# A change to a kernel

A Trainium2 kernel in Tile. Each change is traced through the code before it is run; then its result is given, and at the end why.

## The inputs

From the reference program:

~~~python
D_MODEL = 1024
BATCH = 1
SEQ = 256
DEPTH = 4
N_MIXERS = 3
MOBA_HEADS = 8
MOBA_HEAD_DIM = D_MODEL // MOBA_HEADS
MOBA_BLOCK = 256
MOBA_TOPK = 3
MOBA_Q_BLOCK = 64
SCONV_WIDTH = 3
GDN_HEADS = 8
GDN_HEAD_DIM = D_MODEL // GDN_HEADS
GDN_CONV_WIDTH = 4
GDN_CHUNK = 64
FFN_DIM = 2816
FFN_CONV_WIDTH = 3
NORM_EPS = 1e-6
NEG_INF = -1e30
N_MOBA = (DEPTH + 2) // 3
N_SCONV = (DEPTH + 1) // 3
N_GDN = DEPTH // 3
kernel_name = 'hybrid_moba_shortconv_gdn_convffn'
_drawn_inputs = setup_inputs
def setup_inputs(seed: int = 0) -> dict:
    key = jax.random.key(seed)
    ks = jax.random.split(key, 24)
    f32 = jnp.float32
    d = D_MODEL
    def dense(k, shape):
        return jax.random.normal(k, shape, f32) * (shape[-2] ** -0.5)
    def gain(k, shape):
        return 1.0 + 0.02 * jax.random.normal(k, shape, f32)
    def conv(k, shape):
        return jax.random.normal(k, shape, f32) * (shape[-2] ** -0.5)
    dt = jnp.exp(jax.random.uniform(ks[14], (N_GDN, GDN_HEADS), f32, math.log(1e-3), math.log(1e-1)))
    return {
        'x': jax.random.normal(ks[0], (BATCH, SEQ, d), f32),
        'mix_norm': gain(ks[1], (DEPTH, d)),
        'ffn_norm': gain(ks[2], (DEPTH, d)),
        'final_norm': gain(ks[3], (d,)),
        'moba_w_qkv': dense(ks[4], (N_MOBA, d, 3 * d)),
        'moba_w_o': dense(ks[5], (N_MOBA, d, d)),
        'sconv_w_in': dense(ks[6], (N_SCONV, d, 3 * d)),
        'sconv_conv': conv(ks[7], (N_SCONV, SCONV_WIDTH, d)),
        'sconv_w_out': dense(ks[8], (N_SCONV, d, d)),
        'gdn_w_in': dense(ks[9], (N_GDN, d, 4 * d + 2 * GDN_HEADS)),
        'gdn_conv': conv(ks[10], (N_GDN, GDN_CONV_WIDTH, 3 * d)),
        'gdn_a_log': jnp.log(jax.random.uniform(ks[11], (N_GDN, GDN_HEADS), f32, 1.0, 16.0)),
        'gdn_dt_bias': dt + jnp.log(-jnp.expm1(-dt)),
        'gdn_norm': gain(ks[12], (N_GDN, GDN_HEAD_DIM)),
        'gdn_w_o': dense(ks[13], (N_GDN, d, d)),
        'ffn_w_up': dense(ks[15], (DEPTH, d, 2 * FFN_DIM)),
        'ffn_conv': conv(ks[16], (DEPTH, FFN_CONV_WIDTH, 2 * FFN_DIM)),
        'ffn_w_down': dense(ks[17], (DEPTH, FFN_DIM, d)),
    }
def setup_inputs(seed=0):
    import zlib
    import numpy as np
    out = dict(_drawn_inputs(seed))
    spreads = {}
    factors = {}
    for name, (base, spread) in spreads.items():
        noise = np.random.default_rng([zlib.crc32(name.encode()), seed]).standard_normal(out[name].shape)
        drawn = base * np.exp(spread * noise) if base else spread * noise
        out[name] = jnp.asarray(drawn.astype(out[name].dtype))
    for name, factor in factors.items():
        out[name] = (out[name] * factor).astype(out[name].dtype)
    return out
~~~

## The kernel

This version passes the check below. Parts that the changes do not touch are left out, as marked.

~~~python
from contextlib import ExitStack
import numpy as np
import concourse.bass as bass
import concourse.tile as tile
from concourse import mybir
from concourse._compat import with_exitstack
F32 = mybir.dt.float32
F32R = mybir.dt.float32r
AF = mybir.ActivationFunctionType
ALU = mybir.AluOpType
PSUM = bass.MemoryType.PSUM
P = 128
D = 1024
T = 256
DEPTH = 4
KB = D // P
H = 8
FFN = 2816
FB = FFN // P
EPS = 1e-6
CH = 8
CW = CH * P
N_MOBA, N_SCONV, N_GDN = 2, 1, 1
G_H = 4
BLK = 16
NB = 6
GDN_FILL = "q0 q1 q2 q3 q4 q5 q6 q7 v0 z0 v1 v2 v3 z1 z2 z3"
PRIO = (1, 0)
WARM = 5
OUT = [slice(0, 1), slice(1, 3), slice(3, 5), slice(5, 7), slice(7, 8)]
TILE = 0.327
LAG = 1.75
L_HEAD, L_SOFTMAX, L_TURN, L_MIX, L_READY = 3.5, 9.0, 1.0, 2.5, 0.5
L_QK, L_V, L_LEN, L_SYS, L_BLOCKS, L_JOIN, L_XI, L_PM, L_OUT = 6.0, 6.0, 1.0, 0.5, 6.0, 13.0, 1.0, 2.5, 1.0
PV_MIX = 0
PV_FFN = PV_MIX + DEPTH * KB
PV_FIN = PV_FFN + DEPTH * KB
PV_SC = PV_FIN + KB
PV_GC = PV_SC + 3 * KB
PV_FC = PV_GC + 4 * 3 * KB
PV_GN = PV_FC + DEPTH * 3 * 2 * FB
PV_N = PV_GN + 1
C_ID = 0
C_ONE = C_ID + P
C_BASE = C_ONE + P
C_TRI = C_BASE + 3 * P
C_NEG = C_TRI + P
C_BD = C_NEG + P
C_LV = C_BD + P
C_UP = C_LV + P
C_EO = C_UP + P
C_ST = C_EO + 2
C_N = C_ST + 2 * H
def constants():
# ... lines 55 to 71 left out
    return c
def plan(n_k, *cuts):
    return [(g, ks) for groups, cut in cuts for ks in (range(cut), range(cut, n_k)) for g in groups if ks]
PAIRS = [(n, n + 1) for n in range(0, KB, 2)]
PLAN_ALL = plan(KB, (PAIRS, KB))
PLAN_HALVES = plan(KB, (PAIRS, KB // 2))
PLAN_DOWN = plan(FB, (PAIRS[:2], FB - 5), (PAIRS[2:3], FB), ([(KB - 2,), (KB - 1,)], FB))
QK_GROUPS = [(0, 1)] + [(h,) for h in range(2, H)]
class Stream:
    RAW, AHEAD, FINE = 4, 5, 4
    def __init__(self, nc, pool, dram, n):
        self.nc, self.pool, self.dram, self.n = nc, pool, dram, n
        self.raw, self.parts = {}, {}
        self.loaded = self.split = self.piece = 0
        self.at = 0
        self.later = []
    def pieces(self, c):
        n = 2 if c < self.FINE else 1
        return [slice(i * CW // n, (i + 1) * CW // n) for i in range(n)]
    def load_piece(self):
        c = self.loaded
        if c < self.n:
            if self.piece == 0:
                self.raw[c] = self.pool.tile([P, CW], F32, name="wraw", bufs=self.RAW)
# ... lines 96 to 103 left out
    def load(self):
        c = self.loaded
        while self.loaded == c and c < self.n:
            self.load_piece()
    def convert(self):
        c = self.split
        if c < self.n:
# ... lines 111 to 113 left out
            hi = self.pool.tile([P, CW], F32R, name="whi", bufs=self.AHEAD + 1)
            lo = self.pool.tile([P, CW], F32R, name="wlo", bufs=self.AHEAD + 1)
# ... lines 116 to 120 left out
            self.load()
    def take(self, n=1):
        c, o = divmod(self.at, CH)
        if o == 0:
            self.parts.pop(c - 1, None)
            while self.split < min(self.n, c + self.AHEAD):
                self.convert()
        self.at += n
        hi, lo = self.parts[c]
        s = slice(o * P, (o + n) * P)
        return hi[:, s], lo[:, s]
class Weave:
    def __init__(self):
        self.t, self.done, self.steps = 0.0, {}, []
    def set(self, name, lag=0.0):
        self.done[name] = self.t + lag
    def add(self, step):
        self.steps.append([self.t, step])
    def due(self, at):
        return max((self.done.get(n, 1e9) for n in at), default=self.t) if isinstance(at, tuple) else at
    def pump(self):
        while True:
            step = next((s for s in self.steps if self.due(s[0]) <= self.t), None)
            if step is None:
                return
            try:
                cost, wait = next(step[1])
                self.t += cost
                step[0] = wait if isinstance(wait, tuple) else self.t + wait
            except StopIteration:
                self.steps.remove(step)
    def until(self, at):
        while self.due(at) > self.t:
            self.t = min([self.due(at)] + [self.due(s[0]) for s in self.steps])
            assert self.t < 1e9, (at, [s[0] for s in self.steps])
            self.pump()
    def run(self, fill):
        for f in fill:
            if isinstance(f, tuple):
                self.until(f)
            else:
                self.t += f
            self.pump()
        while self.steps:
            self.until(min(self.due(s[0]) for s in self.steps))
            self.pump()
@with_exitstack
def trunk(ctx: ExitStack, tc: tile.TileContext, xT, wstream, pvec, cst, wba, hv, out):
    nc = tc.nc
    V, S, G = nc.vector, nc.scalar, nc.gpsimd
    keep = ctx.enter_context(tc.tile_pool(name="keep", bufs=1))
    wpool = ctx.enter_context(tc.tile_pool(name="wpool", bufs=1))
    psum = ctx.enter_context(tc.tile_pool(name="psum", bufs=1, space=PSUM))
    tmp = ctx.enter_context(tc.tile_pool(name="tmp", bufs=2))
    x = keep.tile([P, KB, T], F32, name="x")
    xht = keep.tile([P, KB, T], F32R, name="xh")
    xlt = keep.tile([P, KB, T], F32R, name="xl")
    xh, xl = [[z[:, k, :] for k in range(KB)] for z in (xht, xlt)]
    pv = keep.tile([P, PV_N], F32, name="pv")
    cs = keep.tile([P, C_N], F32, name="cs")
    xg = []
    half8 = keep.tile([P, 2, 8], F32, name="half8")
    V.memset(half8[:, 0], -0.5)
    V.memset(half8[:, 1], 0.5)
    warm = keep.tile([P, 8], F32, name="warm")
    S.activation(warm, half8[:, 0], AF.Square)
    ws = Stream(nc, wpool, wstream, wstream.shape[0])
    nc.sync.dma_start(out=pv[:, :PV_SC], in_=pvec[:, :PV_SC])
    for k in range(KB):
        nc.sync.dma_start(out=x[:, k], in_=xT[:, k])
        ws.load_piece()
    nc.sync.dma_start(out=cs[:, :C_TRI], in_=cst[:, :C_TRI])
    ws.later = [(pv[:, PV_SC:], pvec[:, PV_SC:]), (cs[:, C_TRI:], cst[:, C_TRI:])]
    class Tensor:
        last = None
        def matmul(self, *a, **k):
            self.last = nc.tensor.matmul(*a, **k)
        def transpose(self, *a, **k):
            self.last = nc.tensor.transpose(*a, **k)
    PE = Tensor()
    idle = keep.tile([P, T], F32, name="idle")
    V.memset(idle, 0.0)
    for _ in range(WARM):
        PE.matmul(psum.tile([P, 512], F32, name="sm", bufs=4)[:, :T], lhsT=idle[:, :P], rhs=idle,
                  start=True, stop=True)
    def after(inst):
        tc.add_manual_dep(inst.ins, PE.last.ins.name, mybir.DependencyInfo(
            mybir.DependencyClass.NoSync, mybir.DependencyReason.SCHED_ONLY), reason="a DMA's latency")
# ... lines 209 to 211 left out
    def bank(tag, bufs=4):
        return psum.tile([P, 512], F32, name=tag, bufs=bufs)
    def col(c):
        return pv[:, c:c + 1]
    sums = []
    def feed(n, gain, square=True):
        xn = x[:, n, :]
        if gain is not None:
            S.activation(xh[n], xn, AF.Copy, scale=col(gain + n))
            V.scalar_tensor_tensor(xl[n], xn, col(gain + n), xh[n].bitcast(F32),
                                   op0=ALU.mult, op1=ALU.subtract)
        if square:
            squares(n, KB - 1 if gain is None else KB)
        if gain is None:
            S.activation(xg[0][:, n, :], xn, AF.Copy, scale=col(PV_FIN + n))
    def squares(n, apart=KB):
        if n == 0:
            sums.clear()
        sq = tmp.tile([P, T], F32, name="sq", bufs=5)
        S.activation(sq, x[:, n, :], AF.Square)
        if 0 < n < apart:
            G.tensor_add(sums[0], sums[0], sq)
        else:
            sums.append(sq)
    wv = Weave()
    ctx.enter_context(tc.manual_schedule(engines={mybir.EngineType.PE}))
    class Norm:
        def steps(self, copy=True):
            wv.done.pop("norm", None)
            if not sums:
                for n in range(KB):
                    squares(n)
            ps = bank("sm")
            for i, sq in enumerate(sums):
                for j in range(2):
                    PE.matmul(ps[:, j:j + 1], lhsT=sq[:, j * P:(j + 1) * P], rhs=ones[:, 0:1],
                              start=(i == 0 and j == 0), stop=(i == len(sums) - 1), skip_group_check=True)
            ms = tmp.tile([P, 2], F32, name="ms")
            V.tensor_scalar(ms, ps[:, 0:2], 1.0 / D, EPS, op0=ALU.mult, op1=ALU.add)
            self.rt = tmp.tile([P, 2], F32, name="rt")
            G.tensor_tensor(self.rt, ms, half8[:, 0, 0:2], op=ALU.pow)
            yield 0.3, 1.5 * LAG
            pb = bank("sm")
            for j in range(2):
                PE.matmul(pb[:, j * P:(j + 1) * P], lhsT=self.rt[:, j:j + 1].to_broadcast([P, P]), rhs=ident,
                          start=True, stop=True)
            self.rb = pb[:, :T]
            if copy:
                self.rb = tmp.tile([P, T], F32, name="rb")
                S.copy(self.rb, pb[:, :T])
            self.rb2 = self.rb.unsqueeze(1).to_broadcast([P, 2, T])
            wv.set("norm")
            yield 0.45, 0
    def product(ps, n, rh, rl):
        for k in range(n):
            wh, wl = ws.take()
            PE.matmul(ps, lhsT=wh, rhs=rh[k], start=(k == 0), stop=False, skip_group_check=True)
            PE.matmul(ps, lhsT=wh, rhs=rl[k], start=False, stop=False, skip_group_check=True)
            PE.matmul(ps, lhsT=wl, rhs=rh[k], start=False, stop=(k == n - 1), skip_group_check=True)
            yield TILE
    def products(pss, ks, n, rh, rl, width=2):
        for k in ks:
            for ps in pss:
                for g in range(width):
                    wh, wl = ws.take()
                    po = ps[:, g * T:(g + 1) * T]
                    first, last = k == 0 and g == 0, k == n - 1
                    PE.matmul(po, lhsT=wh, rhs=rh[k], start=first, stop=False, skip_group_check=True)
                    PE.matmul(po, lhsT=wh, rhs=rl[k], start=False, stop=False, skip_group_check=True)
                    PE.matmul(po, lhsT=wl, rhs=rh[k], start=False, stop=last, skip_group_check=True)
                yield width * TILE
    def pairs(z):
        return z.rearrange("p (g t) -> p g t", g=2)
    def residual(n_k, rh, rl, gain, order, needs=None):
        pss = {}
        for blocks, ks in order:
            n, w = blocks[0], len(blocks)
            if needs:
                yield needs[ks.start]
            if ks.start == 0:
                pss[n] = bank("mm")
            yield from products([pss[n]], ks, n_k, rh, rl, w)
            if ks.stop == n_k:
                xn = x[:, n:n + w, :]
                V.tensor_add(xn, xn, pss.pop(n)[:, :w * T].rearrange("p (g t) -> p g t", g=w))
                for n in blocks:
                    feed(n, gain)
    def split(dst_h, dst_l, src):
        S.copy(dst_h, src)
        V.tensor_sub(dst_l, src, dst_h.bitcast(F32))
    def conv(y, u, taps):
        S.activation(y, u, AF.Copy, scale=col(taps[0]))
        for d, c in enumerate(taps[1:], 1):
            V.scalar_tensor_tensor(y[:, d:], u[:, :T - d], col(c), y[:, d:], op0=ALU.mult, op1=ALU.add)
    def ffn(l, gain):
        base = PV_FC + l * 3 * 2 * FB
        nm = Norm()
        with tc.tile_pool(name=f"ffn{l}", bufs=1) as pool:
            ah = pool.tile([P, FB, T], F32R, name="ah")
            al = pool.tile([P, FB, T], F32R, name="al")
            def gate(j, ps):
                yield 0, ("norm",)
                u = pool.tile([P, 2, T], F32, name="u", bufs=2)
                V.tensor_mul(u, pairs(ps), nm.rb2)
                y = pool.tile([P, 2, T], F32, name="y", bufs=2)
                for g in range(2):
                    conv(y[:, g, :], u[:, g, :],
                         [base + k * 2 * FB + g * FB + j for k in (2, 1, 0)])
                S.activation(y[:, 0, :], y[:, 0, :], AF.Silu)
                a = pool.tile([P, T], F32, name="a", bufs=2)
                V.tensor_mul(a, y[:, 0, :], y[:, 1, :])
                split(ah[:, j, :], al[:, j, :], a)
            def fill():
                for j in range(FB):
                    ps = bank("mm")
                    yield from products([ps], range(KB), KB, xh, xl)
                    if j == 0:
                        wv.add(nm.steps())
                    wv.add(gate(j, ps))
                yield from residual(FB, [ah[:, j, :] for j in range(FB)], [al[:, j, :] for j in range(FB)],
                                    gain, PLAN_DOWN)
            wv.run(fill())
    def moba(gain):
        scale = P ** -0.5
        nm = Norm()
        with tc.tile_pool(name="moba", bufs=1) as pool:
            rq = pool.tile([P, 2, T], F32, name="rq")
            pT = pool.tile([P, H, 3, P], F32, name="pT")
            v = pool.tile([P, 2, D], F32, name="v")
            oh = pool.tile([P, H, T], F32R, name="oh")
            ol = pool.tile([P, H, T], F32R, name="ol")
            rows = (slice(0, P), slice(P, 3 * P))
            def head(h, ps):
                yield 0, ("norm",)
                if h == 0:
                    V.tensor_scalar(rq[:, 0, :], nm.rb, -scale, None, op0=ALU.mult)
                    V.tensor_copy(rq[:, 1, :], nm.rb)
                qk = pool.tile([P, 2, T], F32, name="qk", bufs=2)
                V.tensor_mul(qk, pairs(ps), rq)
                nb = pool.tile([P, 3 * P], F32, name="nb", bufs=2)
                S.mul(nb, cs[:, C_BASE:C_BASE + 3 * P], 2.0 ** -(h + 1))
                yield 0, L_HEAD
                sc = bank("sm")
                PE.matmul(sc[:, :P], lhsT=qk[:, 0, :P], rhs=qk[:, 1, :P], start=True, stop=True)
                PE.matmul(sc[:, P:3 * P], lhsT=qk[:, 0, P:], rhs=qk[:, 1, :], start=True, stop=True)
                p = pool.tile([P, 3 * P], F32, name="p", bufs=2)
                st = pool.tile([P, 6], F32, name="st", bufs=2)
                for i, s in enumerate(rows):
                    V.tensor_tensor_reduce(out=p[:, s], in0=sc[:, s], in1=nb[:, s], scale=1.0, scalar=3e38,
                                           op0=ALU.add, op1=ALU.min, accum_out=st[:, i:i + 1])
                    S.activation(p[:, s], p[:, s], AF.Exp, bias=st[:, i:i + 1], scale=-1.0,
                                 accum_out=st[:, 2 + i:3 + i])
                V.reciprocal(st[:, 4:6], st[:, 2:4])
                for i, s in enumerate(rows):
                    V.tensor_scalar(p[:, s], p[:, s], st[:, 4 + i:5 + i], None, op0=ALU.mult)
                yield 0.65, L_SOFTMAX
                pt = bank("sm")
                for i in range(3):
                    PE.transpose(pt[:, i * P:(i + 1) * P], p[:, i * P:(i + 1) * P], ident)
                S.copy(pT[:, h].rearrange("p a b -> p (a b)"), pt[:, :3 * P])
                wv.set(f"p{h}", L_TURN)
                yield 0.16, 0
            def mix(half, pss):
                for t in range(2):
                    S.activation(v[:, t, half * 512:(half + 1) * 512], pss[t], AF.Copy, scale=nm.rt[:, t:t + 1])
                yield 0, L_MIX
                for h in range(4 * half, 4 * half + 4):
                    yield 0, (f"p{h}",)
                    po = bank("sm")
                    hs = slice(h * P, (h + 1) * P)
                    PE.matmul(po[:, :T], lhsT=v[:, 0, hs], rhs=pT[:, h, 0:2, :], start=True, stop=False)
                    PE.matmul(po[:, P:T], lhsT=v[:, 1, hs], rhs=pT[:, h, 2, :], start=False, stop=True)
                    split(oh[:, h, :], ol[:, h, :], po[:, :T])
                    yield 0.65, 0
                wv.set(f"o{half}", L_READY)
            def fill():
                for n in list(wv.done):
                    if n != "norm":
                        wv.done.pop(n)
                for hs in QK_GROUPS:
                    pss = [bank("mm") for _ in hs]
                    yield from products(pss, range(KB), KB, xh, xl)
                    if hs[0] == 0:
                        wv.add(nm.steps())
                    for h, ps in zip(hs, pss):
                        wv.add(head(h, ps))
                for half in range(2):
                    pss = [bank("mm") for _ in range(2)]
                    for k in range(KB):
                        wh, wl = ws.take(4)
                        for t in range(2):
                            th, tl = xh[k][:, t * P:(t + 1) * P], xl[k][:, t * P:(t + 1) * P]
                            PE.matmul(pss[t], lhsT=th, rhs=wh, start=(k == 0), stop=False)
                            PE.matmul(pss[t], lhsT=tl, rhs=wh, start=False, stop=False)
                            PE.matmul(pss[t], lhsT=th, rhs=wl, start=False, stop=(k == KB - 1))
                        yield 4 * TILE
                    wv.add(mix(half, pss))
                yield from residual(H, [oh[:, h, :] for h in range(H)], [ol[:, h, :] for h in range(H)], gain,
                                    PLAN_HALVES, {0: ("o0",), KB // 2: ("o1",)})
            wv.run(fill())
    def sconv(gain):
        nm = Norm()
        with tc.tile_pool(name="sconv", bufs=1) as pool:
            r2 = pool.tile([P, T], F32, name="r2")
            yh = pool.tile([P, KB, T], F32R, name="yh")
            yl = pool.tile([P, KB, T], F32R, name="yl")
            def gate(j, pcx, pb):
                yield 0, ("norm",)
                if j == 0:
                    V.tensor_mul(r2, nm.rb, nm.rb)
                c = pool.tile([P, T], F32, name="c", bufs=2)
                V.tensor_mul(c, pcx[:, :T], r2)
                V.tensor_mul(c, c, pcx[:, T:])
                y = pool.tile([P, T], F32, name="y", bufs=2)
                conv(y, c, [PV_SC + k * KB + j for k in (2, 1, 0)])
                V.tensor_mul(y, y, nm.rb)
                V.tensor_mul(y, y, pb[:, :T])
                split(yh[:, j, :], yl[:, j, :], y)
            def fill():
                for j in range(KB):
                    pcx, pb = bank("mm"), bank("mm")
                    yield from products([pcx], range(KB), KB, xh, xl)
                    if j == 0:
                        wv.add(nm.steps())
                    yield from product(pb[:, :T], KB, xh, xl)
                    wv.add(gate(j, pcx, pb))
                yield from residual(KB, [yh[:, j, :] for j in range(KB)], [yl[:, j, :] for j in range(KB)], gain,
                                    PLAN_ALL)
            wv.run(fill())
    def gdn(gain):
        nm = Norm()
        NS = 2 * G_H
        with tc.tile_pool(name="gdn", bufs=1) as pool, \
                tc.tile_pool(name="gdn_dram", bufs=2, space=bass.MemoryType.DRAM) as dram:
            wb = pool.tile([P, KB, 2 * H], F32, name="wb")
            hp = pool.tile([P, 2 * H], F32, name="hp")
            nc.sync.dma_start(out=wb, in_=wba)
            nc.sync.dma_start(out=hp, in_=hv)
            ws2 = pool.tile([P, KB, 4 * H], F32R, name="ws2")
            S.copy(ws2[:, :, :2 * H], wb)
            V.tensor_sub(ws2[:, :, 2 * H:], wb, ws2[:, :, :2 * H].bitcast(F32))
            bt = pool.tile([P, 2, H], F32, name="bt")
            g = pool.tile([P, 2, H], F32, name="g")
            gc = pool.tile([P, 3, H], F32, name="gc")
            dl = pool.tile([P, H], F32, name="dl")
            eg = pool.tile([P, H], F32, name="eg")
            neg = pool.tile([P, H], F32, name="neg")
            yh, yl = {}, {}
            def big(dt=F32):
                return pool.tile([P, NS, P], dt, name="big", bufs=NB)
            def taps(q, h):
                return [PV_GC + k * 3 * KB + q * KB + h for k in (3, 2, 1, 0)]
            def gates():
                e = pool.tile([P, 2, H], F32, name="e")
                ea = pool.tile([P, H], F32, name="ea")
                pg = bank("sm")
                for k in range(KB):
                    PE.matmul(pg[:4 * H, :T], lhsT=ws2[:, k, :], rhs=xh[k], start=(k == 0), stop=False)
                    PE.matmul(pg[:4 * H, :T], lhsT=ws2[:, k, :], rhs=xl[k], start=False, stop=(k == KB - 1))
                yield 1.75, ("norm",)
                gs = pool.tile([4 * H, T], F32, name="gs")
                S.copy(gs, pg[:4 * H, :T])
                yield 0, LAG
                pba = bank("sm")
                for t in range(2):
                    PE.matmul(pba[:, t * 16:(t + 1) * 16], lhsT=gs[:, t * P:(t + 1) * P],
                              rhs=cs[:4 * H, C_ST:C_ST + 2 * H], start=True, stop=True)
                for t in range(2):
                    V.tensor_scalar(bt[:, t, :], pba[:, t * 16:t * 16 + H], nm.rt[:, t:t + 1], None, op0=ALU.mult)
                    V.scalar_tensor_tensor(g[:, t, :], pba[:, t * 16 + H:t * 16 + 16], nm.rt[:, t:t + 1], hp[:, H:],
                                           op0=ALU.mult, op1=ALU.add)
# ... lines 483 to 487 left out
                S.activation(e, e, AF.Ln, bias=1.0)
                V.tensor_scalar(bt, bt, 1.0, None, op0=ALU.add)
                V.reciprocal(bt, bt)
                V.scalar_tensor_tensor(g, g, 0.0, e, op0=ALU.max, op1=ALU.add)
                V.scalar_tensor_tensor(g, g, -1.0, ea.unsqueeze(1).to_broadcast([P, 2, H]),
                                       op0=ALU.mult, op1=ALU.mult)
                yield 0, 5 * LAG
                pg = bank("sm")
                PE.matmul(pg[:, 0:2 * H], lhsT=tri, rhs=g.rearrange("p a b -> p (a b)"), start=True, stop=False,
                          skip_group_check=True)
                PE.matmul(pg[:, 2 * H:3 * H], lhsT=ones, rhs=g[:, 0, :], start=False, stop=True,
                          skip_group_check=True)
                V.tensor_copy(gc.rearrange("p a b -> p (a b)"), pg[:, :3 * H])
                V.tensor_sub(dl, gc[:, 2, :], gc[:, 0, :])
                S.activation(dl, dl, AF.Exp)
                S.activation(eg, gc[:, 1, :], AF.Exp)
                V.tensor_scalar(neg, eg, -1.0, None, op0=ALU.mult)
                wv.set("gates")
                yield 0.1, LAG
                for s in halves:
                    yield from decays(s)
            class Half:
                def __init__(self, h0):
                    self.h0, self.y = h0, []
            def decays(s):
                s.dt = big().rearrange("p (a t) i -> p a t i", t=2)
                for a2 in range(0, G_H, 2):
                    pd = bank("sm")
                    for q in range(4):
                        h, t = s.h0 + a2 + q // 2, q % 2
# ... lines 518 to 527 left out
            def queries_keys(h, ps):
                yield 0, ("norm",)
                u = pool.tile([P, 2, T], F32, name="u", bufs=4)
                V.tensor_mul(u, pairs(ps), nm.rb2)
                y = pool.tile([P, 2, T], F32, name="yqk", bufs=H)
                for q in range(2):
                    conv(y[:, q, :], u[:, q, :], taps(q, h))
                yield 0, (f"d{G_H}",)
                S.activation(y, y, AF.Silu)
                halves[h // G_H].y.append(y)
                wv.set(f"q{h}", L_QK)
            def lengths(s):
                s.kt = pool.tile([P, G_H, P], F32, name="kt", bufs=2)
                s.rn = pool.tile([P, 2, NS], F32, name="rn", bufs=2)
                sj = pool.tile([P, 2, NS], F32, name="sj", bufs=2)
                sw = pool.tile([P, G_H], F32, name="sw", bufs=2)
                sm = pool.tile([P, 2, NS], F32, name="sums", bufs=2)
                for a in range(G_H):
                    yield 0, (f"q{s.h0 + a}",)
                    pt = bank("sm")
                    for i in range(4):
                        q, t = divmod(i, 2)
                        PE.transpose(pt[:, i * P:(i + 1) * P], s.y[a][:, q, t * P:(t + 1) * P], ident)
                    S.copy(s.kt[:, a, :], pt[:, 2 * P:3 * P])
                    for i in range(4):
                        q, t = divmod(i, 2)
                        m = 2 * a + t
                        jk = pool.tile([P, P], F32, name="jk", bufs=1)
# ... lines 556 to 558 left out
                V.tensor_scalar(sj[:, 0, :], sm[:, 0, :], EPS, float(P), op0=ALU.add, op1=ALU.mult)
                V.tensor_scalar(sj[:, 1, :], sm[:, 1, :], EPS, None, op0=ALU.add)
                for q in (1, 0):
                    G.tensor_tensor(s.rn[:, q, :], sj[:, q, :], half8[:, q, :], op=ALU.pow)
                s.sk = pool.tile([P, NS], F32, name="sk", bufs=2)
# ... lines 564 to 569 left out
            def systems(s):
                s.aq = pool.tile([P, NS, 2, P], F32, name="aq", bufs=2)
                yield 0, (f"d{s.h0}",)
                for a in range(G_H):
                    y = s.y[a]
                    pk = bank("sm")
                    for t in range(2):
                        ts = slice(t * P, (t + 1) * P)
# ... lines 578 to 587 left out
                d1 = dram.tile([NS * row], F32, name="d1")
# ... lines 589 to 595 left out
            def invert(s):
                nb, d1 = P // BLK, s.d1
                bl = pool.tile([NS * nb, BLK, BLK], F32, name="bl", bufs=1)
# ... lines 599 to 602 left out
                xb = pool.tile([NS * nb, BLK, BLK], F32, name="xb", bufs=1)
                xm = pool.tile([NS * nb, BLK, BLK], F32, name="xm", bufs=1)
# ... lines 605 to 613 left out
                d2 = dram.tile([NS, nb, BLK, BLK], F32, name="d2")
                nc.sync.dma_start(out=d2.rearrange("m b j i -> (m b) j i"), in_=xb)
                xc = pool.tile([P, NS, BLK], F32, name="xc", bufs=1)
                with nc.allow_non_contiguous_dma(reason="16 values of a block's row"):
                    nc.sync.dma_start(out=xc, in_=d2.rearrange("m b j i -> (b j) m i"))
                s.xt32 = pool.tile([P, NS, 2, BLK], F32, name="xt32", bufs=2)
# ... lines 620 to 622 left out
            def turn(s):
                s.xi32 = pool.tile([P, NS, 2 * BLK], F32, name="xi32", bufs=2)
                V.transpose(s.xi32.rearrange("p m i -> p (m i)"), s.xt32.rearrange("p m e i -> p (m e i)"))
            def join16(s):
# ... lines 627 to 648 left out
                s.xt, s.xi = big(), pool.tile([P // 2, NS, P // 2], F32, name="xi", bufs=2)
# ... lines 650 to 658 left out
            def join_half(s, n, starts, lower, xi, xt):
# ... lines 660 to 666 left out
                pm = pool.tile([P, NS, n], F32, name="m4", bufs=6)
                for b in starts:
                    dn = slice(b + n, b + 2 * n)
                    S.mul(pm[dn], wide(pp[dn, :NS * n]), -1.0)
                yield 0.7 * len(starts) * n / 32, LAG
                for b in starts:
                    up, dn = slice(b, b + n), slice(b + n, b + 2 * n)
# ... lines 674 to 676 left out
                    if b in lower:
                        pz = bank("sm")
                        for m in range(NS):
                            PE.matmul(cols(pz[dn], m), lhsT=xt(dn, m), rhs=pm[dn, m, :], start=True, stop=True)
                        S.copy(s.xi[dn, :, up], wide(pz[dn, :NS * n]))
                yield 0.7 * (len(starts) + len(lower)) * n / 32, LAG
            def values(h, ps):
                s, a = halves[h // G_H], h % G_H
                yield 0, ("norm",)
                if a == 0:
                    s.r = big().rearrange("p (t a) i -> p t a i", t=2)
                u = pool.tile([P, 2, T], F32, name="u", bufs=4)
                V.tensor_mul(u, pairs(ps), nm.rb2)
                y = pool.tile([P, 2, T], F32, name="u", bufs=4)
                for q in range(2):
# ... lines 692 to 694 left out
                yield 0, (f"l{s.h0}",)
                pt = bank("sm")
                for i in range(4):
                    q, t = divmod(i, 2)
# ... lines 699 to 706 left out
            def solve(s, t):
                pw = bank("sm")
                for a in range(G_H):
                    PE.matmul(pw[:, a * P:(a + 1) * P], lhsT=s.xt[:, 2 * a + t, :], rhs=s.r[:, t, a, :],
                              start=True, stop=True)
                w = pool.tile([P, G_H, P], F32, name="m4", bufs=6)
                S.copy(w.rearrange("p a i -> p (a i)"), pw)
                return w
            def scores(s, t, w):
                po = bank("sm")
                for a in range(G_H):
                    PE.matmul(po[:, a * P:(a + 1) * P], lhsT=s.aq[:, 2 * a + t, 0, :], rhs=w[:, a, :],
                              start=True, stop=True)
                return po
            def finish(s, t, o):
                if t == 0:
                    s.og = big().rearrange("p (a t) i -> p a t i", t=2)
                jk = pool.tile([P, P], F32, name="jk", bufs=1)
                f = pool.tile([P, 2, G_H], F32, name="f", bufs=2)
# ... lines 726 to 732 left out
                on = pool.tile([P, G_H, P], F32, name="m4", bufs=6)
                V.tensor_mul(on, o, f[:, 1, :].unsqueeze(2).to_broadcast([P, G_H, P]))
                yield 0, 2 * LAG
                pt = bank("sm")
                for a in range(G_H):
                    PE.transpose(pt[:, a * P:(a + 1) * P], on[:, a, :], ident)
# ... lines 739 to 742 left out
            def half(s):
                yield from lengths(s)
                yield 0, L_SYS
                yield from systems(s)
                yield from invert(s)
                yield from join16(s)
                yield from join_half(s, 32, (0, 64), (0,), lambda r, m: s.xi32[r, m, :],
                                     lambda r, m: s.xt32[r, m].rearrange("p e i -> p (e i)"))
                yield from join_half(s, 64, (0,), (), lambda r, m: s.xi[:, m, :], lambda r, m: s.xt[r, m, r])
                yield 0, (f"v{s.h0}", f"v{s.h0 + 2}")
                w = solve(s, 0)
                yield 0.87, LAG
                pst = bank("sm")
                for a in range(G_H):
                    PE.matmul(pst[:, a * P:(a + 1) * P], lhsT=s.kt[:, a, :], rhs=w[:, a, :], start=True, stop=True)
                st = pool.tile([P, G_H, P], F32, name="m4", bufs=6)
                S.copy(st.rearrange("p a i -> p (a i)"), pst)
                po = scores(s, 0, w)
                yield 1.74, LAG / 2
                wv.add(finish(s, 0, po.rearrange("p (a i) -> p a i", a=G_H)))
                ps = bank("sm")
                for a in range(G_H):
                    PE.matmul(ps[:, a * P:(a + 1) * P], lhsT=s.y[a][:, 1, P:], rhs=st[:, a, :],
                              start=True, stop=True)
                for a in range(G_H):
                    h = s.h0 + a
                    V.scalar_tensor_tensor(s.r[:, 1, a, :], ps[:, a * P:(a + 1) * P], neg[:, h:h + 1],
                                           s.r[:, 1, a, :], op0=ALU.mult, op1=ALU.add)
                pq = bank("sm")
                for a in range(G_H):
                    PE.matmul(pq[:, a * P:(a + 1) * P], lhsT=s.y[a][:, 0, P:], rhs=st[:, a, :],
                              start=True, stop=True)
                qs = pool.tile([P, G_H, P], F32, name="m4", bufs=6)
                V.tensor_mul(qs, pq.rearrange("p (a i) -> p a i", a=G_H),
                             eg[:, s.h0:s.h0 + G_H].unsqueeze(2).to_broadcast([P, G_H, P]))
                yield 1.74, LAG
                w = solve(s, 1)
                yield 0.87, LAG
                po = scores(s, 1, w)
                V.tensor_add(qs, qs, po.rearrange("p (a i) -> p a i", a=G_H))
                yield 0.87, LAG
                yield from finish(s, 1, qs)
                for h in range(s.h0, s.h0 + G_H, 2):
                    yield 0, (f"z{h}", f"f{s.h0}")
                    output(h)
                wv.set(f"o{s.h0 // G_H}", L_OUT)
            zs = {}
            def gate(h, ps):
                yield 0, ("norm",)
                z = zs[h] = pool.tile([P, 2, T], F32, name="z", bufs=4)
                V.tensor_mul(z, pairs(ps), nm.rb2)
                S.activation(z, z, AF.Silu)
                wv.set(f"z{h}")
            def output(h):
                n, a = divmod(h, G_H)
                if a == 0:
                    yh[n], yl[n] = [big(F32R).rearrange("p (a t) i -> p a (t i)", t=2) for _ in range(2)]
                    for b in range(G_H):
                        yhs[h + b], yls[h + b] = yh[n][:, b, :], yl[n][:, b, :]
                z = zs.pop(h)
                o2 = halves[n].og[:, a:a + 2].rearrange("p a t i -> p a (t i)")
                V.scalar_tensor_tensor(z, o2, col(PV_GN), z, op0=ALU.mult, op1=ALU.mult)
                split(yh[n][:, a:a + 2, :], yl[n][:, a:a + 2, :], z)
            halves = [Half(0), Half(G_H)]
            yhs, yls = {}, {}
            def fill():
                for n in list(wv.done):
                    if n != "norm":
                        wv.done.pop(n)
                for job in GDN_FILL.split():
                    ps = bank("mm")
                    yield from products([ps], range(KB), KB, xh, xl)
                    if job == "q0":
                        wv.add(nm.steps())
                        wv.add(gates())
                        for n in PRIO:
                            wv.add(half(halves[n]))
                    n = int(job[1:])
                    wv.add({"q": queries_keys, "v": values, "z": gate}[job[0]](n if job[0] == "q" else 2 * n, ps))
                yield from residual(KB, yhs, yls, gain, PLAN_HALVES, {0: ("o0",), KB // 2: ("o1",)})
            wv.run(fill())
    for n in range(KB):
        feed(n, PV_MIX, square=False)
    subs = []
    for l in range(DEPTH):
        kind = l % 3
        subs.append((lambda g, l=l, kind=kind: moba(g) if kind == 0 else sconv(g) if kind == 1
                     else gdn(g), PV_FFN + l * KB))
        subs.append((lambda g, l=l: ffn(l, g), PV_MIX + (l + 1) * KB if l + 1 < DEPTH else None))
    for f, g in subs:
        if g is None:
            fin = ctx.enter_context(tc.tile_pool(name="fin", bufs=1))
            xg.append(fin.tile([P, KB, T], F32, name="xg"))
        f(g)
    nm = Norm()
    wv.add(nm.steps(copy=False))
    wv.run([])
    for i, n in enumerate(OUT):
# ... lines 841 to 843 left out
def tiles(w, cols):
    k = w.shape[0] // P
    t = w.reshape(k, P, w.shape[1] // P, P).transpose(2, 0, 1, 3)
    return t[np.asarray(cols)].reshape(-1, P, P)
def turns(t, n, g):
    return t.reshape(-1, g, n, P, P).transpose(0, 2, 1, 3, 4)
def planned(w, order):
    t = tiles(w, range(KB)).reshape(KB, -1, P, P)
    return np.concatenate([t[list(g), ks.start:ks.stop].swapaxes(0, 1).reshape(-1, P, P) for g, ks in order])
def pack(t):
    return t.reshape(-1, CH, P, P).transpose(0, 2, 1, 3).reshape(-1, P, CW)
def layout(a):
    a = {k: np.asarray(v) for k, v in a.items()}
    parts = []
    n_of = [0, 0, 0]
    for l in range(DEPTH):
# ... lines 860 to 862 left out
        if kind == 0:
            w = a["moba_w_qkv"][j]
            qk = [turns(tiles(w, [c for h in hs for c in (h, H + h)]), KB, 2 * len(hs)) for hs in QK_GROUPS]
            parts.append(pack(np.concatenate([t.reshape(-1, P, P) for t in qk])))
            v = w[:, 2 * D:].reshape(KB, P, 2, 4, P).transpose(2, 0, 3, 1, 4).reshape(-1, P, P)
            parts.append(pack(v))
            parts.append(pack(planned(a["moba_w_o"][j], PLAN_HALVES)))
        elif kind == 1:
            w = a["sconv_w_in"][j]
            cx = turns(tiles(w, [c for i in range(KB) for c in (KB + i, 2 * KB + i)]), KB, 2)
            b = tiles(w, range(KB)).reshape(KB, KB, P, P)
            parts.append(pack(np.concatenate([cx.reshape(KB, 2 * KB, P, P), b], 1)))
            parts.append(pack(planned(a["sconv_w_out"][j], PLAN_ALL)))
        else:
            w = a["gdn_w_in"][j][:, :4 * D]
            cols = []
            for job in GDN_FILL.split():
                n = int(job[1:])
                cols += {"q": [n, H + n], "v": [2 * H + 2 * n, 2 * H + 2 * n + 1],
                         "z": [3 * H + 2 * n, 3 * H + 2 * n + 1]}[job[0]]
            parts.append(pack(turns(tiles(w, cols), KB, 2)))
            parts.append(pack(planned(a["gdn_w_o"][j], PLAN_HALVES)))
        parts.append(pack(turns(tiles(a["ffn_w_up"][l], [c for i in range(FB) for c in (i, FB + i)]), KB, 2)))
        parts.append(pack(planned(a["ffn_w_down"][l], PLAN_DOWN)))
    cols = lambda z: z.reshape(-1, P).T
    pvec = np.concatenate([cols(a[k]) for k in ("mix_norm", "ffn_norm", "final_norm", "sconv_conv",
                                                "gdn_conv", "ffn_conv", "gdn_norm")], 1)
    return {
        "xT": np.ascontiguousarray(a["x"][0].T.reshape(KB, P, T).transpose(1, 0, 2)),
        "wstream": np.concatenate(parts, 0),
# ... lines 893 to 895 left out
        "hv": np.ascontiguousarray(np.broadcast_to(
            np.concatenate([a["gdn_a_log"][0], a["gdn_dt_bias"][0]])[None], (P, 2 * H))),
    }
def kernel(**inputs):
    import concourse.bacc as bacc
    from concourse.bass_utils import run_bass_kernel_spmd
    arrays = layout(inputs)
    nc = bacc.Bacc("TRN2", target_bir_lowering=False, num_devices=1)
    args = [nc.dram_tensor(n, v.shape, mybir.dt.from_np(v.dtype), kind="ExternalInput").ap()
            for n, v in arrays.items()]
    args.append(nc.dram_tensor("out", (P, KB, T), F32, kind="ExternalOutput").ap())
# ... lines 907 to 909 left out
    got = r.results[0]["out"]
    return np.ascontiguousarray(got.transpose(1, 0, 2).reshape(D, T).T)[None]
~~~

## The check

Each version is built for the chip and then run in the instruction-level simulator with its race detector on. The run must end, and the outputs must be finite and agree with the reference within bounds. A version can fail by a data race, a semaphore race, a deadlock, NaN or inf, wrong values, a read of memory that it has not written, or a refusal by the build. The simulator fills memory that was never written with NaN and refuses most reads of bytes that still belong to an earlier tile. Tile gives a tile its slot at its first write; tiles of one tag take their slots in the order in which the code first writes them, while other ready work may be reordered; a deadlock over slots is found when the kernel is built.

## Change 1, to the kernel above

~~~diff
--- before.py
+++ after.py
@@ -280,6 +280,13 @@
                     PE.matmul(po, lhsT=wh, rhs=rl[k], start=False, stop=False, skip_group_check=True)
                     PE.matmul(po, lhsT=wl, rhs=rh[k], start=False, stop=last, skip_group_check=True)
                 yield width * TILE
+    def wide_products(pss, ks, n, rw):
+        for k in ks:
+            for ps in pss:
+                wh, wl = ws.take()
+                PE.matmul(ps, lhsT=wh, rhs=rw[k], start=(k == 0), stop=False, skip_group_check=True)
+                PE.matmul(ps[:, :T], lhsT=wl, rhs=rw[k][:, :T], start=False, stop=(k == n - 1), skip_group_check=True)
+                yield TILE
     def pairs(z):
         return z.rearrange("p (g t) -> p g t", g=2)
     def residual(n_k, rh, rl, gain, order, needs=None):
@@ -296,6 +303,21 @@
                 V.tensor_add(xn, xn, pss.pop(n)[:, :w * T].rearrange("p (g t) -> p g t", g=w))
                 for n in blocks:
                     feed(n, gain)
+    def residual_wide(n_k, rw, gain, order):
+        pss = {}
+        for blocks, ks in order:
+            if ks.start == 0:
+                for n in blocks:
+                    pss[n] = bank("mm")
+            yield from wide_products([pss[n] for n in blocks], ks, n_k, rw)
+            if ks.stop == n_k:
+                for n in blocks:
+                    ps, xn = pss.pop(n), x[:, n, :]
+                    V.tensor_add(xn, xn, ps[:, T:])
+                    V.tensor_add(xn, xn, ps[:, :T])
+                    feed(n, gain)
+    def side_by_side(z):
+        return z.rearrange("p q t -> p (q t)")
     def split(dst_h, dst_l, src):
         S.copy(dst_h, src)
         V.tensor_sub(dst_l, src, dst_h.bitcast(F32))
@@ -307,8 +329,7 @@
         base = PV_FC + l * 3 * 2 * FB
         nm = Norm()
         with tc.tile_pool(name=f"ffn{l}", bufs=1) as pool:
-            ah = pool.tile([P, FB, T], F32R, name="ah")
-            al = pool.tile([P, FB, T], F32R, name="al")
+            aw = pool.tile([P, FB, 2, T], F32R, name="aw")
             def gate(j, ps):
                 yield 0, ("norm",)
                 u = pool.tile([P, 2, T], F32, name="u", bufs=2)
@@ -320,7 +341,7 @@
                 S.activation(y[:, 0, :], y[:, 0, :], AF.Silu)
                 a = pool.tile([P, T], F32, name="a", bufs=2)
                 V.tensor_mul(a, y[:, 0, :], y[:, 1, :])
-                split(ah[:, j, :], al[:, j, :], a)
+                split(aw[:, j, 0, :], aw[:, j, 1, :], a)
             def fill():
                 for j in range(FB):
                     ps = bank("mm")
@@ -328,8 +349,7 @@
                     if j == 0:
                         wv.add(nm.steps())
                     wv.add(gate(j, ps))
-                yield from residual(FB, [ah[:, j, :] for j in range(FB)], [al[:, j, :] for j in range(FB)],
-                                    gain, PLAN_DOWN)
+                yield from residual_wide(FB, [side_by_side(aw[:, j]) for j in range(FB)], gain, PLAN_DOWN)
             wv.run(fill())
     def moba(gain):
         scale = P ** -0.5
@@ -413,8 +433,7 @@
         nm = Norm()
         with tc.tile_pool(name="sconv", bufs=1) as pool:
             r2 = pool.tile([P, T], F32, name="r2")
-            yh = pool.tile([P, KB, T], F32R, name="yh")
-            yl = pool.tile([P, KB, T], F32R, name="yl")
+            yw = pool.tile([P, KB, 2, T], F32R, name="yw")
             def gate(j, pcx, pb):
                 yield 0, ("norm",)
                 if j == 0:
@@ -426,7 +445,7 @@
                 conv(y, c, [PV_SC + k * KB + j for k in (2, 1, 0)])
                 V.tensor_mul(y, y, nm.rb)
                 V.tensor_mul(y, y, pb[:, :T])
-                split(yh[:, j, :], yl[:, j, :], y)
+                split(yw[:, j, 0, :], yw[:, j, 1, :], y)
             def fill():
                 for j in range(KB):
                     pcx, pb = bank("mm"), bank("mm")
@@ -435,8 +454,7 @@
                         wv.add(nm.steps())
                     yield from product(pb[:, :T], KB, xh, xl)
                     wv.add(gate(j, pcx, pb))
-                yield from residual(KB, [yh[:, j, :] for j in range(KB)], [yl[:, j, :] for j in range(KB)], gain,
-                                    PLAN_ALL)
+                yield from residual_wide(KB, [side_by_side(yw[:, j]) for j in range(KB)], gain, PLAN_ALL)
             wv.run(fill())
     def gdn(gain):
         nm = Norm()
~~~

### Trace

1. The diff, in order.
 - `wide_products`: new generator. Per k and per bank it takes one weight tile and issues one matmul over all of `ps` and one over `ps[:, :T]`.
 - `residual_wide`: one `mm` bank per output block (formerly per pair), with two V adds per block.
 - `side_by_side`: flattens `[P, 2, T]` to `[P, 512]`.
 - `ffn`: `ah`, `al` become `aw [P, FB, 2, T]`; the split target and the residual call change.
 - `sconv`: `yh`, `yl` become `yw [P, KB, 2, T]`; likewise split and call.

2. Arithmetic of one block. The first matmul puts wh·rh in columns 0..255 and wh·rl in 256..511. The second adds wl·rh to 0..255. `V.tensor_add(xn, xn, ps[:, T:])` and then `ps[:, :T]` sum all three terms. The old code added the same three products in one region. Only the rounding order differs, by fp32 ulps.

3. Are the accumulate bits right? At k=0, `start=(k == 0)` covers all 512 columns. The Trainium skill's PSUM page says such a matmul clears the bits of the bank on the quadrants written, then sets those of its output. `ps[:, :T]` at k=0 with start False therefore adds. At k=1 both halves add. For FB, k=10 is two adds, and k=21 puts stop on the narrow one. Each block has its own bank, so no second start lands in it: block 1's start hits another bank. Nothing else clears.

4. Does the half `ps[:, T:]` suffer because its matmuls never carry stop? The same PSUM page says `last_mm` has no observable effect. The group check is skipped by `skip_group_check=True`. In `gates`, `pg[:, 0:2 * H]` has `stop=False` under the same flag, the stop falls on other columns, and `pg[:, :3 * H]` is read; that construct is already in the kernel that passes the check. Closed.

5. Operand shapes. `rw[k]` is `aw[:, j]` as `[P, 2, T]` flattened to 512 columns, q and t adjacent, so contiguous. Output is 512 fp32 = 2048 bytes, exactly one bank, and the moving limit is 512. The value matmuls in `moba` already issue 512 columns of F32R `wh` as the moving operand. `lhsT=wh` is 128×128 F32R with F32R moving data. `rw[k][:, :T]` is the high half, q=0.

6. Who writes those bytes? `split(aw[:, j, 0, :], aw[:, j, 1, :], a)`: S copies to q=0, V subtracts `dst_h.bitcast(F32)` into q=1. Both outputs carry dtype F32R, as before. The q order matches the halves used in step 2. In `sconv` `split(yw[:, j, 0, :], yw[:, j, 1, :], y)` agrees.

7. Are all gates traced before their reads? For j=21, `wv.add(gate(j, ps))` comes after the last yield of `products`. `residual_wide` then issues block 0, k=0, whose read is `aw[:, 0]`, and yields TILE. `pump` advances gate 21 to its wait on `norm`, long set, and finishes it in the same loop. The read of `aw[:, 21]` comes only in range(17, 22), after 34 yields for blocks (0,1) and 34 for (2,3). In `sconv`, gate 7 is traced after the first yield; `yw[:, 7]` is first read at yield 15. Both precede the reads.

8. Weight order. `planned` takes `t[list(g), ks.start:ks.stop].swapaxes(0, 1)`, so k is outer and block inner. `wide_products` loops k outer, `ps` inner, one `ws.take()` each. PLAN_DOWN: (0,1) k 0..16, (2,3) k 0..16, (0,1) k 17..21, (2,3) k 17..21, (4,5) k 0..21, then (6,) and (7,). That makes 34+34+10+10+44+22+22 = 176 takes = 8·22. The old code took the same number in the same order, so `o` stays aligned with CH.

9. Do the banks suffice? `bank` gives `mm` 4 slots. In `ffn` the last four holders are j=18..21. Blocks 0, 1, 2, 3 are first written in that order and need those of j=18, 19, 20, 21. The first needs gate 18's `V.tensor_mul(u, pairs(ps), nm.rb2)`, traced earlier. Block 3 needs gate 21's read, traced after the first yield, long before block 3's first matmul.
 Could that gate wait on PE work behind block 3? Its inputs are the bank of j=21 and `nm.rb`, both from earlier PE work. No cycle.
 The peak is four open blocks (0..3), exactly 4 slots. Blocks 4 and 5 take the slots of 0 and 1, whose adds are traced when range(17, 22) ends. Blocks 6 and 7 take those of 2 and 3.

10. Would a fifth block ever be open? PLAN_DOWN cuts only `PAIRS[:2]`, so no. PLAN_ALL yields one pair at a time: 2 open. In `sconv` slots before the residual belong to pcx, pb of j=6 and of j=7. Blocks 0 and 1 take the j=6 pair; blocks 2 and 3 take the j=7 pair after gate 7 is traced. `gdn` and `moba`, with PLAN_HALVES and four pairs, keep `residual`: still four banks.

11. Next subblock. After the last ffn block its banks hold blocks 4..7. The following `products` writes the slot of block 4, released by V adds already traced. These adds need only finished matmuls. `feed(n, gain)` then writes `xh`, `xl` of n, whose earlier PE reads precede them. Order of feeds is still 0..7, so `sums` behaves as before, the `gain is None` case included.

12. V adds: one PSUM and one SBUF input of `[P, 256]` fp32, output SBUF, in place with identical ranges. Legal, since only one tensor input is in PSUM. The two adds on `xn` form a same-engine read-after-write, which Tile tracks and waits on. The next user of the bank waits for both adds, since a release depends on every accessor.

13. Could V read a bank while PE writes it? The add depends on the last matmul of that bank. PE meanwhile is in another of the four banks, so no collision arises. V's read of block 0 and PE's start on another block touch separate slots.

14. Space: `aw` is 22·2·256·4 = 45056 bytes, `ah`+`al` were 2·22528. `yw` equals `yh`+`yl` too. No growth.

15. Timing in `Weave`: formerly `2 * TILE` per six 256-column matmuls; now `TILE` per 768 columns. The model time is unchanged. The loader lines in `load_piece` and `convert` are left out, but the take sequence feeding them is identical.

16. Weighing: no fault found. The riskiest new access is block 3's first write, which fills the fourth `mm` slot; gate 21's `V.tensor_mul(u, pairs(ps), nm.rb2)`, traced 34 or so yields earlier, frees it. The forecast is a pass.

Verdict before the run: it passes the check (chance of passing: 93 in 100).

### Result

The version passed the check. It also gave the right result on a Trainium2 chip.

## Why change 1 passed

A near version deadlocked:

~~~text
DeadlockException: Deadlock detected!
Tile mm_1103 (needed by I-1111, InstMatmult from kernel.py::197) is waiting for a slot of tag 'mm' (without tag= or offset=, a tile's tag is its name) of pool 'psum' (bufs=4); all of that tag's slots are held by mm_1035, mm_1036, mm_1079, mm_1080.
Tile whi_1151 (needed by I-1153, InstTensorCopy from kernel.py::117) is waiting for a slot of tag 'whi' (without tag= or offset=, a tile's tag is its name) of pool 'wpool' (bufs=6); all of that tag's slots are held by whi_1015, whi_1037, whi_1081, whi_1105, whi_1129, whi_997.
[cut]
~~~

From that version to this one (the hunks that bear on the fault; 6 others are left out):

~~~diff
--- before.py
+++ after.py
@@ -290,9 +290,21 @@
     def pairs(z):
         return z.rearrange("p (g t) -> p g t", g=2)
-    def residual(n_k, rw, gain, order, needs=None):
+    def residual(n_k, rh, rl, gain, order, needs=None):
         pss = {}
         for blocks, ks in order:
+            n, w = blocks[0], len(blocks)
             if needs:
                 yield needs[ks.start]
+            if ks.start == 0:
+                pss[n] = bank("mm")
+            yield from products([pss[n]], ks, n_k, rh, rl, w)
+            if ks.stop == n_k:
+                xn = x[:, n:n + w, :]
+                V.tensor_add(xn, xn, pss.pop(n)[:, :w * T].rearrange("p (g t) -> p g t", g=w))
+                for n in blocks:
+                    feed(n, gain)
+    def residual_wide(n_k, rw, gain, order):
+        pss = {}
+        for blocks, ks in order:
             if ks.start == 0:
                 for n in blocks:
@@ -414,5 +427,6 @@
                         yield 4 * TILE
                     wv.add(mix(half, pss))
-                yield from residual(H, [side_by_side(ow[:, h]) for h in range(H)], gain, PLAN_HALVES, {0: ("o0",), KB // 2: ("o1",)})
+                yield from residual(H, [oh[:, h, :] for h in range(H)], [ol[:, h, :] for h in range(H)], gain,
+                                    PLAN_HALVES, {0: ("o0",), KB // 2: ("o1",)})
             wv.run(fill())
     def sconv(gain):
@@ -824,5 +838,5 @@
                     n = int(job[1:])
                     wv.add({"q": queries_keys, "v": values, "z": gate}[job[0]](n if job[0] == "q" else 2 * n, ps))
-                yield from residual(KB, yws, gain, PLAN_HALVES, {0: ("o0",), KB // 2: ("o1",)})
+                yield from residual(KB, yhs, yls, gain, PLAN_HALVES, {0: ("o0",), KB // 2: ("o1",)})
             wv.run(fill())
     for n in range(KB):
~~~

The tightest place is the count of open `mm` banks: `bank` gives the tag 4 slots, and `residual_wide` takes one bank per block at `ks.start == 0`, freed only after `ks.stop == n_k`. Its two plans stay within 4. `PLAN_DOWN` cuts only `PAIRS[:2]`, so blocks 0 to 3 are open and then closed before (4, 5) starts. `PLAN_ALL` cuts nothing, so 2 are open.

`PLAN_HALVES` is different: it runs all four pairs over k 0..3 before any pair reaches k 7. One bank per block would need 8. The passing version keeps `residual` there, with one bank per pair (`pss[n] = bank("mm")`): exactly 4.

The near version sent `moba` and `gdn` through the per-block form. Its message fits: `mm_1103` waits while `mm_1035`, `mm_1036`, `mm_1079`, `mm_1080` hold all slots. These are likely blocks 0 to 3 of the first `moba` residual, with `mm_1103` as block 4; the message does not name the blocks. No holder can close until the later matmuls that stand behind block 4 in the fixed PE order. The `whi_1151` wait is likely a consequence, weights held for stuck matmuls. The rule, slots per tag and release after the last access, comes from the code and the message.

The trace in hindsight. Step 10 decided it: `PLAN_DOWN` cuts "only `PAIRS[:2]`", `PLAN_ALL` has "2 open", and `moba` and `gdn` stay at "still four banks", which is precisely the case the near version broke. Step 9 supplies the four-slot peak and the frees by gates 18 to 21. Recounted: 34+34+10+10+44+22+22 = 176 takes, 22·2·256·4 = 45056 bytes, and gate 21 is traced 34 yields before block 3's first write. Step 15 touches the left-out `load_piece` and `convert` but rests on the identical take sequence. The pass settles step 4's doubt, that the upper half never carries stop, for the builder and simulator; the chip run also gave the right result.

To carry over. When an accumulator is widened from one bank per pair to one per block, count for every plan that uses it the most banks that are open at once, and compare with the tag's `bufs`; a plan that splits k across all groups opens all of them.
